# A change to a kernel

A Trainium2 kernel in raw Bass. Each change is traced through the code before it is run; then its result is given, and at the end why.

## The inputs

From the reference program:

~~~python
D_MODEL = 1024
BATCH = 1
SEQ = 256
DEPTH = 1
N_MIXERS = 2
MLSTM_HEADS = 4
MLSTM_DK = 128
MLSTM_DV = D_MODEL // MLSTM_HEADS
MLSTM_CHUNK = 128
QK_WIDTH = MLSTM_HEADS * MLSTM_DK
V_WIDTH = MLSTM_HEADS * MLSTM_DV
N_GATE_COLS = 4 * MLSTM_HEADS
MLSTM_IN_WIDTH = 2 * QK_WIDTH + 2 * V_WIDTH + N_GATE_COLS
FORGET_BIAS = 3.0
POOL_WINDOWS = (2, 4, 8, 16)
POOL_GROUPS = len(POOL_WINDOWS)
POOL_GROUP_WIDTH = D_MODEL // POOL_GROUPS
D_FF = 4 * D_MODEL
PLE_DIM = 256
N_MLSTM_LAYERS = (DEPTH + N_MIXERS - 1) // N_MIXERS
N_POOL_LAYERS = DEPTH // N_MIXERS
EPS = 1e-6
CHUNK = 64
Q_BLOCK = 128
FOX_HEADS = 8
FOX_HEAD_DIM = 64
FOX_WIDTH = FOX_HEADS * FOX_HEAD_DIM
RWKV_HEADS = 8
RWKV_HEAD_DIM = 64
RWKV_WIDTH = RWKV_HEADS * RWKV_HEAD_DIM
W_LORA = 64
A_LORA = 64
G_LORA = 128
GN_EPS = 64e-5
PEER_HEADS = 8
PEER_N_KEYS = 128
PEER_N_EXPERTS = PEER_N_KEYS * PEER_N_KEYS
PEER_HALF = 128
PEER_TOPK = 16
PEER_TOKEN_BLOCK = 128
DN_ALPHA = (2 * DEPTH) ** 0.25
LN_EPS = 1e-5
def setup_inputs(seed=0):
    out = dict(first_inputs(seed))
    for name, value in second_inputs(seed + 1).items():
        if name != "x":
            out[name + "_2"] = value
    return out
def setup_inputs(seed=0):
    import zlib
    import numpy as np
    out = dict(_drawn_inputs(seed))
    spreads = {}
    factors = {'norm_ple': 5.877,
     'ple_gate_b': 26.945,
     'fox_f_bias_2': 38.144,
     'rwkv_w2_2': 8.0,
     'rwkv_k_k_2': 37.732,
     'rwkv_k_a_2': 3.901,
     'rwkv_ln_g_2': 4.872,
     'rwkv_ln_b_2': 33.527,
     'ln1_b_2': 3.963,
     'ln2_b_2': 5.682}
    for name, (base, spread) in spreads.items():
        noise = np.random.default_rng([zlib.crc32(name.encode()), seed]).standard_normal(out[name].shape)
        drawn = base * np.exp(spread * noise) if base else spread * noise
        out[name] = __import__('jax').numpy.asarray(drawn.astype(out[name].dtype))
    for name, factor in factors.items():
        out[name] = (out[name] * factor).astype(out[name].dtype)
    return out
~~~

## The kernel

This version passes the check below. Parts that the changes do not touch are left out, as marked.

~~~python
from contextlib import ExitStack
import concourse.bass as bass
from concourse import mybir
ALU = mybir.AluOpType
ACT = mybir.ActivationFunctionType
F32 = mybir.dt.float32
F32R = mybir.dt.float32r
BF16 = mybir.dt.bfloat16
U32 = mybir.dt.uint32
AX_X = mybir.AxisListType.X
P = 128
S = 256
NT = S // P
D = 1024
KC = D // P
EPS = 1e-6
LN_EPS = 1e-5
GN_EPS = 64e-5
DN_ALPHA = 2.0 ** 0.25
# ... lines 20 to 29 left out
PH, NK, TOPK = 8, 128, 16
# ... lines 31 to 37 left out
FIRST = {}
_at = 0
for _name, _n in COUNTS:
    FIRST[_name] = _at
    _at += _n
N_ITEMS = _at
RING = 4
# ... lines 45 to 48 left out
    VEC[_name] = _at
    _at += _n
N_VEC = _at
T_MIX, T_HEADS, T_MLP, T_PLE, T_X1, T_MERGED, T_X2 = range(7)
GATE_BANK = [6, 4, 6, 6]
# ... lines 54 to 59 stand in the diff
    ("P0", "I", "T0", False, -1),
    ("T0", "P0", "P1", False, 0), ("P0", "T0", "T1", False, 0),
    ("T1", "X", "X", True, 2), ("T1", "P1", "P0", False, 2),
    ("P1", "T1", "T0", False, 2), ("T0", "X", "X", True, 5),
    ("P0", "T0", "T1", False, 5), ("T1", "X", "X", True, 7),
# ... lines 65 to 71 left out
def bass_blocks(nc, weights, x_in, p_in, vec_in, rows_in, gate_w_in, lora_in, mb_in, fb_in, out, rest_dram, x2_dram):
    with ExitStack() as ctx:
# ... lines 74 to 77 left out
        H = at("H", [P, NT, D], F32, 0)
        XH = at("XH", [P, KC, S], F32R, 8192)
        XL = at("XL", [P, KC, S], F32R, 16384)
        RAW = at("RAW", [P, RING, D], F32, 24576)
        WH = at("WH", [P, RING, D], F32R, 40960)
        WL = at("WL", [P, RING, D], F32R, 57344)
        C0 = 73728
        iota_f = at("iota_f", [P, P], F32, C0)
        ST = at("ST", [P, P], F32, C0 + 512)
        ident = at("ident", [P, P], F32, C0 + 1024)
# ... lines 88 to 111 left out
        XS = at("XS", [P, NT, D], F32, A0)
        LNS = at("LNS", [P, NT, D], F32, A0 + 8192)
# ... lines 114 to 122 left out
        AT = at("AT", [P, 8, MH], F32, A0 + 61504)
# ... lines 124 to 144 left out
        YRH = at("YRH", [P, 4, S], F32R, A0 + 32768)
        YRL = at("YRL", [P, 4, S], F32R, A0 + 36864)
# ... lines 147 to 182 left out
        LG1 = at("LG1", [P, D], F32, A0 + 24576)
        LB1 = at("LB1", [P, D], F32, A0 + 28672)
# ... lines 185 to 207 left out
        LG2 = at("LG2", [P, D], F32, 16384)
        LB2 = at("LB2", [P, D], F32, 20480)
        PS = ctx.enter_context(nc.psum_tensor("PS", [P, 8, 512], F32))
        iota_ps = PS[:, 3, S:S + P]
        sems = {}
        def sem(name):
            if name not in sems:
                sems[name] = ctx.enter_context(nc.semaphore(name))
            return sems[name]
        w_landed = [sem(f"w_landed{i}") for i in range(RING)]
        w_hi, w_lo, w_used = sem("w_hi"), sem("w_lo"), sem("w_used")
        def col(name, c):
            k = VEC[name] + c
# ... lines 221 to 226 stand in the diff
            return x[:, :, :, k, :].rearrange("p q c t -> p (q c) t")
        def w1_bank(m):
            return (4, 5, 2, 3)[m % 4]
        def second_bank(i):
# ... lines 231 to 233 left out
        def plain(ap):
            return ap.bitcast(F32)
        def made(c, part_):
            b = 4 + 2 * (c % 2)
            return PS[:, b:b + 2, :].rearrange("p b (a l j) -> p l j (b a)", a=2, l=2)[:, part_]
# ... lines 239 to 242 left out
        def _(sp):
            for g in range(2):
                k = slice(g * 512, (g + 1) * 512)
                sp.dma_start(H[:, :, k], x_in.rearrange("(t p) d -> p t d", p=P)[:, :, k]).then_inc(
                    sem(f"x_landed{g}"), 16)
            for n in range(RING):
                sp.dma_start(RAW[:, n, :], weights[n]).then_inc(w_landed[n], 16)
            full = (N_ITEMS // RING) * RING
            with sp.Fori(1, N_ITEMS // RING) as i:
                for slot in range(RING):
                    n = i * RING
                    sp.wait_ge(w_lo, n + (slot + 1 - RING))
                    sp.dma_start(RAW[:, slot, :], weights[bass.ds(n + slot, 1)].rearrange("a p d -> p (a d)")).then_inc(w_landed[slot], 16)
            for n in range(full, N_ITEMS):
# ... lines 257 to 265 stand in the diff
            count = [0]
            def link(ins):
                count[0] += 1
                ins.then_inc(made, 1)
                pool.wait_ge(made, count[0])
            def keep(view, pattern, base, cm, op, fill=0.0):
                link(nc.gpsimd.affine_select(out=view, in_=plain(view), compare_op=op, fill=fill, base=base,
                                             pattern=pattern, channel_multiplier=cm))
            link(nc.gpsimd.memset(ident[:, :], 1.0))
            keep(ident[:, :], [[-1, P]], 0, 1, ALU.is_equal)
            nc.gpsimd.memset(eps_c[:, 1:2], GN_EPS).then_inc(sem("consts_ready"), 1)
            link(nc.gpsimd.memset(plain(sel4[:, :, :]), 1.0))
# ... lines 278 to 283 left out
            def split_low(n, slot):
                pool.wait_ge(w_hi, n + 1)
                nc.gpsimd.tensor_tensor(WL[:, slot, :], RAW[:, slot, :], plain(WH[:, slot, :]),
                                        ALU.subtract).then_inc(w_lo, 1)
# ... lines 288 to 321 left out
        def _(act):
            A = nc.scalar.activation
            feed_at = [0]
            def split_high(n, slot, used=None):
                act.wait_ge(w_landed[slot], landed_value(n))
                if used is not None:
                    act.wait_ge(w_used, used)
                nc.scalar.copy(WH[:, slot, :], RAW[:, slot, :]).then_inc(w_hi, 1)
            def landed_value(n):
                return 16 * (n // RING + 1)
            def feed(last):
                while feed_at[0] <= min(last + RING - 1, N_ITEMS - 1):
                    n = feed_at[0]
                    split_high(n, n % RING, n + 1 - RING if n >= RING else None)
                    feed_at[0] += 1
            def used(n):
                feed(n)
                act.wait_ge(w_used, n + 1)
# ... lines 340 to 343 left out
            def root(src, dst, msem):
                act.wait_ge(sem("ms_ready"), msem)
                A(dst, src, ACT.Sqrt).then_inc(sem("sq_ready"), 1)
# ... lines 347 to 355 left out
            def evac_high(r, gain, chunks=range(KC), dst=XH):
                for c in chunks:
                    act.wait_ge(sem("tr_ready"), 4 * r + c // 2 + 1)
                    src = PS[:, 4 + c // 2, (c % 2) * S:(c % 2 + 1) * S]
                    A(dst[:, c, :], src, ACT.Copy, scale=col(gain, c) if gain else 1.0).then_inc(sem("xh_ready"), 1)
# ... lines 361 to 365 left out
            nc.scalar.copy(FWH[:, :, :], gw[:, :, 16:24]).then_inc(sem("gwh_ready"), 1)
# ... lines 367 to 377 left out
            A(GA[:, 2:4, :], f2, ACT.Abs).then_inc(sem("g_act"), 1)
            act.wait_ge(sem("g_act"), 1)
            A(GA[:, 2:4, :], GA[:, 2:4, :], ACT.Exp, scale=-1.0).then_inc(sem("g_act"), 1)
            act.wait_ge(sem("g_act"), 2)
            act.wait_ge(sem("consts_ready"), 2)
            A(GA[:, 2:4, :], GA[:, 2:4, :], ACT.Ln, bias=eps_c[0:MH, 0:1]).then_inc(sem("g_act"), 1)
            feed(FIRST["v"])
            act.wait_ge(sem("m_ready"), 1)
            A(GA[:, 0:2, :], GA[:, 0:2, :], ACT.Exp, scale=-1.0).then_inc(sem("emt_ready"), 1)
            feed(FIRST["v"] + 4)
            act.dma_start(P2[:, :, :], p_in.rearrange("(t p) d -> p t d", p=P)).then_inc(sem("params_landed"), 16)
            for rows, r in ((brow, 1), (nfin, 0)):
                act.dma_start(rows[:, :], rows_in[r:r + 1, :].broadcast_to([P, D])).then_inc(sem("params_landed"), 16)
            feed(FIRST["o"])
            def head_squares(h):
                act.wait_ge(sem("fin_done"), 2 * h + 2)
                for t in range(NT):
                    A(XS[:, t, h * MDV:(h + 1) * MDV], hacc[:, t, h * MDV:(h + 1) * MDV], ACT.Square,
                      accum_out=ST[:, 24 + 4 * t + h:25 + 4 * t + h]).then_inc(sem("hss_ready"), 1)
# ... lines 397 to 400 left out
            for e in range(2 * MH):
# ... lines 402 to 405 left out
                for sb in range(NT):
                    last = A(WE[:, e % 2, sb, :], PS[:, 6 + h % 2, d * S:(d + 1) * S], ACT.Relu,
                             bias=AT[:, 2 * d + sb, h:h + 1])
# ... lines 409 to 481 left out
            def times_mu(m):
# ... lines 483 to 488 left out
                A(Z[:, m % 4, 1:S + 1], PS[:, second_bank(m), 0:S], ACT.Copy, scale=col("mu", m)).then_inc(sem("z_ready"), 1)
            def kk_squared(c):
                act.wait_ge(sem("sh_ready"), K_AT + c + 1)
                A(kk2[:, c, :], SH[:, K_AT + c, :], ACT.Square, scale=col("k_k", c)).then_inc(sem("kksq_ready"), 1)
            for m in range(RW_CHUNKS):
# ... lines 494 to 498 left out
                if m == 2:
                    act.wait_ge(sem("sh_ready"), 2)
                    A(LT[:, 1, :], SH[:, LORA_AT + 1, :], ACT.Sigmoid).then_inc(sem("lt_ready"), 1)
# ... lines 502 to 512 left out
                if m == 7:
                    act.wait_ge(sem("sig_ready"), 2)
                    for c in range(4):
                        last = A(UU[:, c, :], four(2)[:, c, :], ACT.Identity, scale=col("k_a", c),
                                 bias=ST[:, 100 + c:101 + c])
# ... lines 518 to 520 left out
                if m == 9:
                    act.wait_ge(sem("cum_ready"), 1)
                    A(four(0), cum[:, :, :], ACT.Exp, scale=DECAY).then_inc(sem("growth_ready"), 1)
                if m == 12:
                    act.wait_ge(sem("keys_ready"), 2)
                    A(four(2), cum[:, :, :], ACT.Exp, scale=-DECAY).then_inc(sem("growth_ready"), 1)
# ... lines 527 to 531 left out
            def by_token(n):
                act.wait_ge(sem("tok_mm"), n + 1)
                dst = UV[:, n] if n < NCH else BKT[:, n - NCH]
                nc.scalar.copy(dst.rearrange("p q n -> p (q n)"), PS[:, 7, :]).then_inc(sem("tok_ready"), 1)
# ... lines 536 to 550 left out
            nc.scalar.copy(GG[:, :, :].rearrange("p c s -> p (c s)"), PS[:, 0:2, :].rearrange("p b n -> p (b n)")).then_inc(
# ... lines 552 to 555 left out
            A(fr[:, 1, :], fr[:, 0, :], ACT.Abs).then_inc(sem("f_act"), 1)
            act.wait_ge(sem("f_act"), 1)
            A(fr[:, 1, :], fr[:, 1, :], ACT.Exp, scale=-1.0).then_inc(sem("f_act"), 1)
            act.wait_ge(sem("f_act"), 2)
            A(fr[:, 1, :], fr[:, 1, :], ACT.Ln, bias=eps_c[0:FH, 0:1]).then_inc(sem("f_act"), 1)
# ... lines 561 to 567 left out
            def f_exp(h):
# ... lines 569 to 571 left out
                A(PS[:, b, 0:P], fp[:, h % 2, 0:P], ACT.Exp, bias=ST[:, s0 + 2:s0 + 3], scale=FD ** -0.5,
                  accum_out=ST[:, s0 + 4:s0 + 5])
                A(PS[:, b, P:384], fp[:, h % 2, P:384], ACT.Exp, bias=ST[:, s0 + 3:s0 + 4], scale=FD ** -0.5,
                  accum_out=ST[:, s0 + 5:s0 + 6]).then_inc(sem("fexp_ready"), 1)
            def f_pt(h):
# ... lines 577 to 579 left out
                nc.scalar.copy(fpt[:, h % 2, :], PS[:, 4, 0:384]).then_inc(sem("fpt_ready"), 1)
# ... lines 581 to 593 left out
            def yf_high(half):
                act.wait_ge(sem("fo_mm"), 4 * half + 4)
                nc.scalar.copy(YFH[:, 2 * half:2 * half + 2, :].rearrange("p c s -> p (c s)"), PS[:, 5, :]).then_inc(
                    sem("yfh_ready"), 1)
            for h in range(FH):
                c = h // 2
                feed(FIRST["gates"] + 12 + h // 2)
                if h == 4:
                    yf_high(0)
                if h % 2:
                    act.wait_ge(sem("y_mm"), c + 1)
                    nc.scalar.copy(YT[:, :, c * CH_T:(c + 1) * CH_T],
                                   PS[:, 1, 0:S].rearrange("p (q t) -> p q t", q=NPAIR)).then_inc(sem("yt_ready"), 1)
                f_pt(h)
                if h % 2 == 0:
                    act.wait_ge(sem("u_mm"), c + 1)
                    for h2 in range(2):
                        rows = slice(64 * h2, 64 * h2 + 64)
                        last = nc.scalar.copy(UV[rows, c, :, rows],
                                              PS[rows, h2, S:2 * S].rearrange("p (q n) -> p q n", n=RN))
                    last.then_inc(sem("u_ready"), 1)
                if h + 1 < FH:
# ... lines 616 to 621 stand in the diff
            feed(FIRST["p_fox"] + 1)
            for b in range(2):
                act.wait_ge(sem("gn_mm"), 3 + b)
                A(PS[:, 2 + b, :], PS[:, 2 + b, :], ACT.Ln, bias=eps_c[:, 1:2], scale=1.0 / RN).then_inc(
                    sem("gn_act"), 1)
            act.wait_ge(sem("gn_act"), 2)
            for b in range(2):
                A(PS[:, 2 + b, :], PS[:, 2 + b, :], ACT.Exp, scale=-0.5).then_inc(sem("rstd_ready"), 1)
            feed(FIRST["p_fox"] + 2)
            for b in range(2):
                act.wait_ge(sem("yr_ready"), b + 1)
                nc.scalar.copy(YRH[:, 2 * b:2 * b + 2, :].rearrange("p c s -> p (c s)"), PS[:, 2 + b, :]).then_inc(
                    sem("yrh_ready"), 1)
            feed(FIRST["p_rwkv"] + 3)
# ... lines 636 to 654 stand in the diff
                nc.scalar.copy(QH[:, m, :], PS[:, 4 + m % 4, 0:S]).then_inc(sem("qh_ready"), 1)
            used(FIRST["keys"] + 1)
            for t in range(NT):
                nc.scalar.copy(SC[:, t, :, :].rearrange("p l k -> p (l k)"),
                               PS[:, 4 * t:4 * t + 4, :].rearrange("p b n -> p (b n)")).then_inc(sem("u_bank_free"), 1)
            act.wait_ge(sem("u_bank_free"), NT)
            act.wait_ge(sem("consts_ready"), 3)
            nc.scalar.copy(iota_ps, iota_f[:, :])
            U0 = FIRST["u"]
            feed(U0)
            assert feed_at[0] == U0 + RING
            def u_evac(i, half):
                act.wait_ge(w_used, U0 + 4 * i + 2 * half + 2)
                A(HS[:, bass.ds(4 * i + 2 * half, 2), :], PS[:, half, :].rearrange("p (j s) -> p j s", j=2),
# ... lines 669 to 701 left out
            def split_high_dyn(first, rel, c):
                slot = (first + c) % RING
                act.wait_ge(w_landed[slot], 16 * ((first + c) // RING + 1) + 4 * (rel - c))
                act.wait_ge(w_used, rel + (first + 1 - RING))
                nc.scalar.copy(WH[:, slot, :], RAW[:, slot, :]).then_inc(w_hi, 1)
# ... lines 707 to 709 left out
            A(be[:, :, :, :], be[:, :, :, :], ACT.Exp).then_inc(sem("bexp_ready"), 1)
# ... lines 711 to 716 left out
            nc.scalar.copy(GH[:, :], PS[:, 3, 0:S]).then_inc(sem("ijgT_ready"), 1)
# ... lines 718 to 726 left out
            act.wait_ge(w_used, FIRST["v_table"])
            act.dma_start(LG2[:, :], rows_in[4:5, :].broadcast_to([P, D])).then_inc(sem("ln2_landed"), 16)
            act.dma_start(LB2[:, :], rows_in[5:6, :].broadcast_to([P, D])).then_inc(sem("ln2_landed"), 16)
            V0 = FIRST["v_table"]
            def c_high(j, slot, first=False):
                if not first:
                    act.wait_ge(w_used, j + (V0 + 1 - RING))
# ... lines 734 to 756 left out
            act.dma_start(H[:, :, :].rearrange("p t d -> p (t d)"), x2_dram).then_inc(sem("x2_back"), 16)
            for c in range(4):
                c_high(NK // 2 + c, c)
            with act.Fori(NK // 8, NK // 4 - 1) as i:
# ... lines 761 to 767 stand in the diff
            tp = nc.tensor.transpose
            def transposes(r, src, name, value, chunks=range(KC)):
                pe.wait_ge(sem(name), value)
                for c in chunks:
                    for t in range(NT):
                        dst = PS[:, 4 + c // 2, (c % 2) * S + t * P:(c % 2) * S + (t + 1) * P]
                        last = tp(dst, src[:, t, c * P:(c + 1) * P], ident[:, :])
                    if c % 2:
                        last.then_inc(sem("tr_ready"), 1)
            first, second = range(4), range(4, KC)
            def roots_as_row(r, bank):
                pe.wait_ge(sem("rs_ready"), r + 1)
                for t in range(NT):
                    k = 16 + 2 * r + t
                    last = mm(PS[:, bank, t * P:(t + 1) * P], ST[:, k:k + 1].broadcast_to([P, P]), ident[:, :],
                              start=True, stop=True)
                last.then_inc(sem("row_mm"), 1)
            def activations(r):
                return lambda k: wait("xl_ready", KC * r + k + 1)
            def split(pairs, dst, start, stop):
                for k, (a, b) in enumerate(pairs):
                    last = mm(dst, a, b, start=start and k == 0, stop=stop and k == len(pairs) - 1)
                return last
            def form_a(first, groups, per_group, xh, xl, bank=lambda g: 2 * (g % 2), free=None, ready=None, behind=None):
                n = first
                for g in range(groups):
                    if free:
                        free(g)
                    for i in range(per_group):
                        if ready and g == 0:
                            ready(i)
                        pe.wait_ge(w_lo, n + 1)
                        for kk in range(2):
                            k = 2 * i + kk
                            wh = WH[:, n % RING, kk * 512:(kk + 1) * 512]
                            wl = WL[:, n % RING, kk * 512:(kk + 1) * 512]
                            for t in range(NT):
                                h, l = xh[:, k, t * P:(t + 1) * P], xl[:, k, t * P:(t + 1) * P]
                                last = split([(h, wh), (h, wl), (l, wh)], PS[:, bank(g) + t, :],
                                             k == 0, k == 2 * per_group - 1)
                        last.then_inc(w_used, 1)
                        n += 1
                        if behind:
                            behind(g, i)
            def item_b(n, dst, chunks=range(KC), ready=None):
                pe.wait_ge(w_lo, n + 1)
                for k in chunks:
                    if ready:
                        ready(k // 2 * 2 + 1)
                    wh, wl = WH[:, n % RING, k * P:(k + 1) * P], WL[:, n % RING, k * P:(k + 1) * P]
                    last = split([(wh, XH[:, k, :]), (wh, XL[:, k, :]), (wl, XH[:, k, :])], dst, k == 0, k == KC - 1)
                if k == KC - 1:
                    last.then_inc(w_used, 1)
# ... lines 821 to 824 left out
            def wait(name, value):
                if value > 0:
                    pe.wait_ge(sem(name), value)
# ... lines 828 to 837 left out
            small_gates(PS[0:16, 3, 0:S], GWH[:, :, 0:16], GWL[:, :, 0:16], ready=activations(T_MIX)).then_inc(
# ... lines 839 to 850 left out
            form_a(FIRST["v"], 2, 4, XH, XL, bank=lambda g: 2 * g, free=lambda g: wait("gr_ready", 1) if g == 0 else None)
            def output_gate(e):
# ... lines 853 to 857 left out
                pe.wait_ge(w_lo, n + 1)
                for kk in range(2):
                    k = 2 * (e % 4) + kk
                    wh, wl = WH[:, n % RING, kk * 512:(kk + 1) * 512], WL[:, n % RING, kk * 512:(kk + 1) * 512]
# ... lines 862 to 864 left out
                last.then_inc(w_used, 1)
# ... lines 866 to 948 left out
            form_a(FIRST["ple_gate"], 2, 4, YH, YL, bank=lambda g: 4 + 2 * g,
                   ready=lambda i: activations(T_PLE)(2 * i + 1),
# ... lines 951 to 1039 left out
            def gate_part(j):
                g, n, k = j // 8, FIRST["gates"] + j // 2, j % 8
                bank = GATE_BANK[g]
# ... lines 1043 to 1047 left out
                wh, wl = WH[:, n % RING, at_:at_ + 512], WL[:, n % RING, at_:at_ + 512]
# ... lines 1049 to 1161 left out
            def fox_item(c):
                n = FIRST["p_fox"] + c
                pe.wait_ge(w_lo, n + 1)
                for kk in range(2):
                    k = 2 * (c % 2) + kk
                    wh = WH[:, n % RING, kk * 512:(kk + 1) * 512]
                    wl = WL[:, n % RING, kk * 512:(kk + 1) * 512]
                    for t in range(NT):
                        h, l = YFH[:, k, t * P:(t + 1) * P], YFL[:, k, t * P:(t + 1) * P]
                        last = split([(h, wh), (h, wl), (l, wh)], PS[:, 4 + 2 * (c // 2) + t, :], k == 0, k == 3)
                last.then_inc(w_used, 1)
# ... lines 1173 to 1179 left out
                wait("ysq_ready", b + 1)
                mm(PS[:, 2 + b, :], blk_ones[:, :], T[0][:, 2 * b:2 * b + 2, :], start=True, stop=True).then_inc(
                    sem("gn_mm"), 1)
            fox_item(1)
# ... lines 1184 to 1199 stand in the diff
                pe.wait_ge(w_lo, n + 1)
                for j in range(LISTS // 2):
                    l = i * (LISTS // 2) + j
                    wh, wl = WH[:, n % RING, j * NK:(j + 1) * NK], WL[:, n % RING, j * NK:(j + 1) * NK]
                    for t in range(NT):
                        h, lo = QH[:, l, t * P:(t + 1) * P], QL[:, l, t * P:(t + 1) * P]
                        last = split([(h, wh), (h, wl), (lo, wh)], PS[:, 4 * t + l // 4, (l % 4) * NK:(l % 4 + 1) * NK],
                                     True, True)
                last.then_inc(w_used, 1)
# ... lines 1209 to 1220 left out
            def u_body(i, gates=False, first=False):
                for c in range(4):
# ... lines 1223 to 1225 left out
                    pe.wait_ge(w_lo, 4 * i + (U0 + c + 1))
                    for k in range(KC):
                        wh, wl = WH[:, slot, k * P:(k + 1) * P], WL[:, slot, k * P:(k + 1) * P]
                        last = split([(wh, XH[:, k, :]), (wh, XL[:, k, :]), (wl, XH[:, k, :])],
                                     PS[:, c // 2, (c % 2) * S:(c % 2 + 1) * S], k == 0, k == KC - 1)
                    last.then_inc(w_used, 1)
# ... lines 1232 to 1236 left out
            for a in range(3):
                for t in range(NT):
                    k = a * S + t * P
                    last = tp(PS[:, 2 + a // 2, (a % 2) * S + t * P:(a % 2) * S + (t + 1) * P], ijg[:, t, a, :],
                              ident[:, :])
            last.then_inc(sem("ijg_mm"), 1)
            with pe.Fori(IJG_AT, NK // 8) as i:
                u_body(i)
            u_body(NK // 8, gates=True, first=True)
# ... lines 1246 to 1269 stand in the diff
            step = sem("dve_step")
            steps = [0]
            def link(ins):
                steps[0] += 1
                ins.then_inc(step, 1)
                dve.wait_ge(step, steps[0])
            def wait(name, value):
                if value > 0:
                    dve.wait_ge(sem(name), value)
            def used(n):
                dve.wait_ge(w_used, n + 1)
            def mean_eps(dst, src, scale, eps):
                V.tensor_scalar(dst, src, scale, eps, ALU.mult, ALU.add).then_inc(sem("ms_ready"), 1)
            def root_mean(r):
# ... lines 1284 to 1287 left out
                V.scalar_tensor_tensor(rs, ST[:, 8 + 2 * r:10 + 2 * r], 1.0 / D, rs, ALU.mult, ALU.add).then_inc(
                    sem("ms_ready"), 1)
                wait("sq_ready", r + 1 if r == 0 else r + 4)
# ... lines 1291 to 1295 left out
            def low_half(r, gain, chunks=range(KC), hi=XH, lo=XL):
                for c in chunks:
                    wait("xh_ready", 8 * r + c // 2 * 2 + 2)
                    V.scalar_tensor_tensor(lo[:, c, :], PS[:, 4 + c // 2, (c % 2) * S:(c % 2 + 1) * S],
                                           col(gain, c) if gain else 1.0, plain(hi[:, c, :]), ALU.mult,
                                           ALU.subtract).then_inc(sem("xl_ready"), 1)
# ... lines 1302 to 1341 left out
            V.tensor_tensor(GRS[:, 2:4, :], GA[:, 6:8, :], plain(GRS[:, 0:2, :]), ALU.subtract).then_inc(
# ... lines 1343 to 1368 left out
            def finish(e):
# ... lines 1370 to 1375 left out
                for t in range(NT):
                    ins = V.tensor_scalar(den[t], raw[t], -1.0, least[t], ALU.mult, ALU.max)
                link(ins)
                for t in range(NT):
                    ins = V.scalar_tensor_tensor(den[t], raw[t], least[t], den[t], ALU.max, ALU.max)
# ... lines 1381 to 1405 left out
                last.then_inc(sem("xs_ready"), 1)
# ... lines 1407 to 1422 left out
            def add_to_h(at_, per_group, alpha=None, half=None, bank=lambda g: 2 * (g % 2), groups=range(2)):
                for g in groups:
                    used(at_ + per_group * (g + 1) - 1)
                    for t in range(NT):
                        k = slice(g * 512, (g + 1) * 512)
                        src = PS[:, bank(g) + t, :]
                        if alpha is None:
                            last = V.tensor_tensor(H[:, t, k], H[:, t, k], src, ALU.add)
                        else:
                            sums = ST[:, 80 + 2 * g + t:81 + 2 * g + t]
                            last = V.scalar_tensor_tensor(H[:, t, k], H[:, t, k], alpha[:, t:t + 1], src, ALU.mult, ALU.add,
                                                          accum_out=sums)
                    last.then_inc(sem("h_sum" if half is None else half), 1)
# ... lines 1436 to 1462 left out
            for h2 in range(2):
                rows = slice(64 * h2, 64 * h2 + 64)
                ins = V.tensor_copy(eye[rows, :], ident[rows, rows])
# ... lines 1466 to 1497 left out
            def shift(m):
# ... lines 1499 to 1580 left out
            def inverse_inputs(half):
                wait("inv_parts", 8 * half + 8)
                units = slice(UNITS * half, UNITS * half + UNITS)
                V.tensor_tensor(MINV[:, units, :], inv["P0"][:, units, :],
                                eye[:, :].unsqueeze(1).broadcast_to([P, UNITS, CH_T]), ALU.add).then_inc(sem("inv_in"), 1)
# ... lines 1586 to 1607 left out
            V.tensor_scalar(fr[:, 0, :], fr[:, 0, :], fbias[:, 0:1], None, ALU.add).then_inc(sem("fr_ready"), 1)
# ... lines 1609 to 1615 left out
            V.tensor_tensor(frs[:, 1, P:384], fr[:, 2, :], plain(frs[:, 0, P:384]), ALU.subtract).then_inc(
# ... lines 1617 to 1621 left out
            def f_max(h):
# ... lines 1623 to 1628 left out
                link(V.tensor_tensor_reduce(out=fp[:, h % 2, P:384], in0=PS[:, b, P:384], in1=mask_f[:, :],
                                            scale=1.0, scalar=3.0 * NEG, op0=ALU.add, op1=ALU.max,
                                            accum_out=ST[:, s0 + 1:s0 + 2]))
# ... lines 1632 to 1659 left out
            def yf_low(half):
                wait("yfh_ready", half + 1)
                V.tensor_tensor(flat(YFL[:, 2 * half:2 * half + 2, :]), PS[:, 5, :],
                                flat(plain(YFH[:, 2 * half:2 * half + 2, :])), ALU.subtract).then_inc(sem("yfl_ready"), 1)
# ... lines 1664 to 1674 left out
            for h in range(FH):
# ... lines 1676 to 1680 left out
                elif c < NCH - 1:
                    next_state(c)
                if h == 4:
                    yf_low(0)
                if h + 1 < FH:
# ... lines 1686 to 1700 stand in the diff
                for c in (2 * b, 2 * b + 1):
                    piece = PS[:, 2 + b, (c % 2) * S:(c % 2 + 1) * S]
# ... lines 1703 to 1712 stand in the diff
                for t in range(NT):
                    last = V.tensor_tensor(XS[:, t, k], PS[:, 4 + 2 * g + t, :], SG[:, t, k], ALU.mult)
                last.then_inc(sem("pf_out"), 1)
            wait("pf_out", 2)
            for g in range(2):
                used(FIRST["p_rwkv"] + 2 * g + 1)
                k = slice(g * 512, (g + 1) * 512)
                for t in range(NT):
                    ins = V.tensor_tensor(PS[:, 2 * g + t, :], PS[:, 2 * g + t, :],
                                          SG[:, t, D + g * 512:D + (g + 1) * 512], ALU.mult)
                link(ins)
# ... lines 1724 to 1758 stand in the diff
                    sem("ql_ready"), 1)
            wait("u_bank_free", NT)
            for t in range(NT):
                def best(values, top, index, lists, n):
                    for r in range(2):
                        for l in range(lists):
                            ins = V.max(top(l)[:, 8 * r:8 * r + 8], values(l))
                        link(ins)
                        for l in range(lists):
                            ins = V.max_index(index(l)[:, 8 * r:8 * r + 8], top(l)[:, 8 * r:8 * r + 8], values(l))
                        link(ins)
                        if r == 0:
                            for l in range(lists):
                                ins = V.match_replace(values(l), top(l)[:, 0:8], values(l), -3.0e38)
                            link(ins)
# ... lines 1774 to 1810 left out
            def tokens(t, n):
# ... lines 1812 to 1824 left out
            def gate(i, c, first=False):
# ... lines 1826 to 1831 left out
                V.tensor_reduce(sums, PS[:, b:b + 2, :].rearrange(
                    "p b (a l j) -> p j (b a) l", a=2, l=2)[:, first_half], AX_X, ALU.add).then_inc(sem("sums_ready"), 1)
# ... lines 1834 to 1836 left out
                V.tensor_tensor(rest, rest, made(c, 1)[:, second_half], ALU.add).then_inc(sem("gated"), 1)
# ... lines 1838 to 1841 left out
            def c_low(j, c):
                dve.wait_ge(sem("ch_ready"), j + 1)
                hs = HS[:, j, :] if isinstance(j, int) else HS[:, bass.ds(j, 1), :].rearrange("p a s -> p (a s)")
                V.tensor_tensor(CL[:, c, :], hs, plain(CH[:, c, :]), ALU.subtract).then_inc(sem("cl_ready"), 1)
# ... lines 1846 to 1858 left out
            def v_low(j, c):
                slot = (FIRST["v_table"] + c) % RING
                dve.wait_ge(w_hi, j + (FIRST["v_table"] + 1))
                V.tensor_tensor(WL[:, slot, :], RAW[:, slot, :], plain(WH[:, slot, :]), ALU.subtract).then_inc(w_lo, 1)
            wait("u_bank_free", NT + NK // 2)
            dve.wait_ge(w_lo, FIRST["v_table"])
# ... lines 1865 to 1870 left out
                for c in range(4):
                    v_low(4 * i + RING + c, c)
                    c_low(4 * i + RING + c, c)
            with dve.Fori(S // 16 + 1, NK // 4) as i:
# ... lines 1875 to 1889 stand in the diff
    from concourse.bass_utils import run_bass_kernel_spmd
    a = {k: np.asarray(v) for k, v in inputs.items()}
    def form_a(w):
        k, n = w.shape
        return w.reshape(k // 256, 2, P, n // 512, 512).transpose(3, 0, 2, 1, 4).reshape(-1, P, D)
    def form_b(w):
        return w.reshape(KC, P, -1, P).transpose(2, 1, 0, 3).reshape(-1, P, D)
# ... lines 1897 to 1900 left out
    parts = {
        "qk": form_b(w1[:, :1024]),
        "v": form_a(w1[:, 1024:2048]),
        "o": form_a(w1[:, 2048:3072]),
        "mix_out": form_a(a["mlstm_w_out"][0]),
        "w1": form_b(a["mlp_w1"][0]),
        "w2": form_a(a["mlp_w2"][0]),
        "ple_gate": form_a(a["ple_gate_w"][0]),
        "ple": form_a(a["ple_w"][0]),
        "rwkv": form_b(w2[:, fox:rw])[RW_ORDER],
        "fox_qk": form_b(w2[:, :1024]),
        "fox_v": form_a(w2[:, 1024:1536]),
# ... lines 1913 to 1919 stand in the diff
        "v_table": a["peer_v_2"][0].reshape(NK, NK, D).transpose(1, 0, 2),
    }
    for name, n in COUNTS:
        assert parts[name].shape == (n, P, D), name
    mu = a["rwkv_mu_2"].reshape(1, RW_CHUNKS, P)[:, RW_ORDER]
    vectors = [a["norm_mix"], a["norm_mlp"], a["norm_ple"], a["mlstm_head_norm"], mu, a["rwkv_w0_2"],
               a["rwkv_a0_2"], a["rwkv_k_k_2"], a["rwkv_k_a_2"], a["rwkv_r_k_2"], a["rwkv_ln_g_2"], a["rwkv_ln_b_2"],
               a["norm_final"].reshape(1, D)]
    columns = lambda w: w.reshape(KC, P, -1).transpose(1, 0, 2)
# ... lines 1929 to 1949 left out
~~~

## The check

Each version is built for the chip and then run in the instruction-level simulator with its race detector on. The run must end, and the outputs must be finite and agree with the reference within bounds. A version can fail by a data race, a semaphore race, a deadlock, NaN or inf, wrong values, a read of memory that it has not written, or a refusal by the build. The simulator fills memory that was never written with NaN and refuses most reads of bytes that still belong to an earlier tile. The race detector takes semaphore waits and drains, with what follows from them, as order. Queue order serves between TensorE's matmuls and transposes, except in the row-tile case below; on another engine it does not order a compute instruction's write after an earlier compute instruction's read, whatever the distance. It also counts as data races, when nothing orders them, two engines on one PSUM bank and 32-partition quadrant, reads included; two matmuls from different row tiles of one tiling mode into one bank and quadrant; and two Pool instructions in which different Q7 cores both read or both write the same 16 partitions, the cores being counted from each operand's start partition. A wait on an engine's compute instruction covers its earlier compute instructions. Most reads of SBUF or PSUM bytes last written under another tensor's name are refused, padding included.

## Change 1, to the kernel above

~~~diff
--- before.py
+++ after.py
@@ -54,6 +54,7 @@
 GATE_PARTS = [2] * 8 + [1] * 6 + [0]
 GATE_OUT_AT = {3: 0, 8: 1, 14: 2}
 F0_AT = 9
+W_O_ORDER = [0, 1, 4, 5, 2, 3, 6, 7]
 RW_ORDER = [12, 13, 4, 5, 6, 7, 0, 1, 2, 3, 8, 9, 10, 11]
 LORA_AT, K_AT, R_AT, V_AT = 0, 2, 6, 10
 INVERSE = [
@@ -221,6 +222,8 @@
             return vec[:, k:k + 1]
         def four(bank):
             return PS[:, bank:bank + 2, :].rearrange("p b (a s) -> p (b a) s", a=2)
+        def tile_pair(t, b):
+            return PS[:, 4 - 4 * t + b, 0:S].rearrange("p (c s) -> p c s", c=2)
         def chunked(x):
             return x.rearrange("p c (n t) -> p (c n) t", t=CH_T)
         def part(x, k):
@@ -257,9 +260,11 @@
                 sp.wait_ge(w_lo, n + 1 - RING)
                 sp.dma_start(RAW[:, n % RING, :], weights[n]).then_inc(w_landed[n % RING], 16)
             for t in range(NT):
-                sp.wait_ge(sem("y_ready"), t + 1)
-                sp.dma_start(out[t * P:(t + 1) * P, :], H[:, t, :]).then_inc(sem("y_stored"), 16)
-            sp.wait_ge(sem("y_stored"), 16 * NT)
+                for g in range(2):
+                    k = slice(g * 512, (g + 1) * 512)
+                    sp.wait_ge(sem("y_ready"), 2 * t + g + 1)
+                    sp.dma_start(out[t * P:(t + 1) * P, k], H[:, t, k]).then_inc(sem("y_stored"), 16)
+            sp.wait_ge(sem("y_stored"), 16 * 2 * NT)
         @block.gpsimd
         def _(pool):
             made = sem("pool_made")
@@ -616,6 +621,7 @@
                     f_exp(h + 1)
             yf_high(1)
             gate_out(3)
+            A(ST[:, 127:128], ST[:, 127:128], ACT.Ln)
             for b in range(2):
                 act.wait_ge(sem("yc_ready"), b + 1)
                 A(T[0][:, 2 * b:2 * b + 2, :], YC[:, 2 * b:2 * b + 2, :], ACT.Square).then_inc(sem("ysq_ready"), 1)
@@ -636,19 +642,32 @@
             act.wait_ge(w_used, FIRST["p_rwkv"])
             act.dma_start(LG1[:, :], rows_in[2:3, :].broadcast_to([P, D])).then_inc(sem("ln1_landed"), 16)
             act.dma_start(LB1[:, :], rows_in[3:4, :].broadcast_to([P, D])).then_inc(sem("ln1_landed"), 16)
-            evac_high(T_MERGED, None)
-            feed(FIRST["w_o"] + 7)
+            evac_high(T_MERGED, None, range(4))
+            feed(FIRST["w_o"] + 1)
+            evac_high(T_MERGED, None, range(4, KC))
+            feed(FIRST["w_o"] + 3)
             def layer_norm(k, ms_val):
                 root_table()
-                act.wait_ge(sem("mean_ready"), k + 1)
                 for t in range(NT):
-                    last = A(LNS[:, t, :], H[:, t, :], ACT.Square, bias=ST[:, 88 + 2 * k + t:89 + 2 * k + t],
-                             accum_out=ST[:, 92 + 2 * k + t:93 + 2 * k + t])
-                last.then_inc(sem("var_ready"), 1)
-                root(ST[:, 96 + 2 * k:98 + 2 * k], ST[:, 96 + 2 * k:98 + 2 * k], ms_val)
+                    if k == 0 and t:
+                        feed(FIRST["w_o"] + 6)
+                        tile_high(0)
+                    c = 2 * k + t
+                    act.wait_ge(sem("mean_ready"), c + 1)
+                    A(LNS[:, t, :], H[:, t, :], ACT.Square, bias=ST[:, 88 + c:89 + c],
+                      accum_out=ST[:, 92 + c:93 + c]).then_inc(sem("var_ready"), 1)
+                    root(ST[:, 96 + c:97 + c], ST[:, 96 + c:97 + c], ms_val + t)
+                if k == 0:
+                    feed(FIRST["w_o"] + 7)
+                    tile_high(1)
+            def tile_high(t):
+                tokens = slice(t * P, (t + 1) * P)
+                for b in range(4):
+                    act.wait_ge(sem("tr_ready"), 4 * (T_X2 + t) + b + 1)
+                    nc.scalar.copy(XH[:, 2 * b:2 * b + 2, tokens], tile_pair(t, b)).then_inc(
+                        sem("xh_ready"), 1)
             layer_norm(0, 9)
-            evac_high(T_X2, None)
-            act.wait_ge(sem("x2_ready"), NT)
+            act.wait_ge(sem("x2_ready"), 2 * NT)
             act.dma_start(x2_dram, H[:, :, :].rearrange("p t d -> p (t d)")).then_inc(sem("x2_stored"), 16)
             for m in range(LISTS):
                 used(FIRST["peer_q"] + m)
@@ -761,7 +780,7 @@
                 for c in range(4):
                     split_high_dyn(V0, 4 * i + RING + c, c)
                     c_high(4 * i + RING + c, c)
-            layer_norm(1, 10)
+            layer_norm(1, 11)
         @block.tensor
         def _(pe):
             mm = nc.tensor.matmul
@@ -1184,16 +1203,46 @@
             wait("gate_out", 4)
             fox_item(2)
             fox_item(3)
-            form_a(FIRST["p_rwkv"], 2, 2, YRH, YRL, ready=lambda i: wait("yrl_ready", i + 1))
-            def merged_half(i):
-                if i % 2 == 0:
-                    transposes(T_MERGED, XS, "xs_ready", 4 + i // 2, chunks=range(2 * i, 2 * i + 4))
+            def item_a(n, i, xh, xl, bank, start, stop, tiles=range(NT)):
+                pe.wait_ge(w_lo, n + 1)
+                for kk in range(2):
+                    k = 2 * i + kk
+                    wh = WH[:, n % RING, kk * 512:(kk + 1) * 512]
+                    wl = WL[:, n % RING, kk * 512:(kk + 1) * 512]
+                    for t in tiles:
+                        h, l = xh[:, k, t * P:(t + 1) * P], xl[:, k, t * P:(t + 1) * P]
+                        last = split([(h, wh), (h, wl), (l, wh)], PS[:, bank + t, :], start and kk == 0,
+                                     stop and kk == 1)
+                return last
+            for g in range(2):
+                for i in range(2):
+                    wait("yrl_ready", i + 1)
+                    item_a(FIRST["p_rwkv"] + 2 * g + i, i, YRH, YRL, 2 * g, i == 0, i == 1).then_inc(w_used, 1)
+                    if (g, i) == (1, 0):
+                        transposes(T_MERGED, XS, "xs_ready", 4, chunks=range(4))
+            for j in range(4):
+                g, i = W_O_ORDER[j] // 4, W_O_ORDER[j] % 4
                 activations(T_MERGED)(2 * i + 1)
-            form_a(FIRST["w_o"], 2, 4, XH, XL, ready=merged_half)
-            for g in range(2):
-                transposes(T_X2, H, "x2_ready", g + 1, chunks=range(4 * g, 4 * g + 4))
+                item_a(FIRST["w_o"] + j, i, XH, XL, 2 * g, i == 0, False).then_inc(w_used, 1)
+                if j == 1:
+                    transposes(T_MERGED, XS, "xs_ready", 5, chunks=range(4, KC))
+            for t in range(NT):
+                for j in range(4, 8):
+                    g, i = W_O_ORDER[j] // 4, W_O_ORDER[j] % 4
+                    activations(T_MERGED)(2 * i + 1)
+                    last = item_a(FIRST["w_o"] + j, i, XH, XL, 2 * g, False, i == 3, [t])
+                    if t == NT - 1:
+                        last.then_inc(w_used, 1)
+                if t == 0:
+                    last.then_inc(sem("tile_done"), 1)
+            for t in range(NT):
+                for c in range(KC):
+                    wait("x2_ready", 2 * t + c // 4 + 1)
+                    last = tp(tile_pair(t, c // 2)[:, c % 2, :], H[:, t, c * P:(c + 1) * P], ident[:, :])
+                    if c % 2:
+                        last.then_inc(sem("tr_ready"), 1)
             form_b(FIRST["peer_q"], LISTS, lambda m: PS[:, 4 + m % 4, 0:S], lambda m: wait("ql_ready", m - 3),
-                   ready=activations(T_X2))
+                   ready=lambda k: wait("xl_ready", KC * T_X2 + 4 + k // 2 + 1))
             wait("ql_ready", LISTS)
             for i in range(2):
                 n = FIRST["keys"] + i
@@ -1246,24 +1295,26 @@
             with pe.Fori(NK // 8 + 1, NK // 4) as i:
                 u_body(i, gates=True)
             V0 = FIRST["v_table"]
-            def v_item(j, c, start=False, stop=False):
+            def v_item(j, c, start=False, stop=False, tiles=range(NT)):
                 slot = (V0 + c) % RING
                 pe.wait_ge(w_lo, j + (V0 + 1))
                 pe.wait_ge(sem("cl_ready"), j + 1)
-                for t in range(NT):
+                for t in tiles:
                     h, l = CH[:, c, t * P:(t + 1) * P], CL[:, c, t * P:(t + 1) * P]
                     for half in range(2):
                         wh = WH[:, slot, half * 512:(half + 1) * 512]
                         wl = WL[:, slot, half * 512:(half + 1) * 512]
                         last = split([(h, wh), (h, wl), (l, wh)], PS[:, 2 * t + half, :], start, stop)
-                last.then_inc(w_used, 1)
+                return last
             for c in range(4):
-                v_item(c, c, start=(c == 0))
+                v_item(c, c, start=(c == 0)).then_inc(w_used, 1)
             with pe.Fori(1, NK // 4 - 1) as i:
                 for c in range(4):
-                    v_item(4 * i + c, c)
-            for c in range(4):
-                v_item(NK - 4 + c, c, stop=(c == 3))
+                    v_item(4 * i + c, c).then_inc(w_used, 1)
+            for t in range(NT):
+                for c in range(4):
+                    last = v_item(NK - 4 + c, c, stop=(c == 3), tiles=[t])
+                last.then_inc(sem("tile_done"), 1)
         @block.vector
         def _(dve):
             V = nc.vector
@@ -1686,15 +1737,15 @@
                     f_max(h + 1)
                     f_norm(h + 1)
             two = lambda x, b: flat(x[:, 2 * b:2 * b + 2, :])
+            yf_low(1)
             for b in range(2):
                 wait("gn_mm", b + 1)
                 V.scalar_tensor_tensor(two(YC, b), PS[:, b, :], -1.0 / RN, two(YT, b), ALU.mult,
                                        ALU.add).then_inc(sem("yc_ready"), 1)
-            yf_low(1)
             wait("lnb_ready", 1)
             wait("gg_ready", 1)
             wait("yc_ready", 2)
-            for b in range(2):
+            def normed_heads(b):
                 wait("rstd_ready", b + 1)
                 rstd = PS[:, 2 + b, :]
                 link(V.tensor_tensor(rstd, two(YC, b), rstd, ALU.mult))
@@ -1703,10 +1754,14 @@
                     ins = V.scalar_tensor_tensor(piece, piece, col("ln_g", c), BON[:, c, :], ALU.mult, ALU.add)
                 link(ins)
                 V.tensor_tensor(rstd, rstd, two(GG, b), ALU.mult).then_inc(sem("yr_ready"), 1)
-            for b in range(2):
+            def yr_low(b):
                 wait("yrh_ready", b + 1)
                 V.tensor_tensor(two(YRL, b), PS[:, 2 + b, :], two(plain(YRH), b), ALU.subtract).then_inc(
                     sem("yrl_ready"), 1)
+            normed_heads(0)
+            normed_heads(1)
+            yr_low(0)
+            yr_low(1)
             for g in range(2):
                 used(FIRST["p_fox"] + 2 * g + 1)
                 k = slice(g * 512, (g + 1) * 512)
@@ -1724,35 +1779,42 @@
                 for t in range(NT):
                     last = V.tensor_tensor(XS[:, t, k], XS[:, t, k], PS[:, 2 * g + t, :], ALU.add)
                 last.then_inc(sem("xs_ready"), 1)
-            low_half(T_MERGED, None)
-            add_to_h(FIRST["w_o"], 4, ST[:, 104:106])
-            def layer_norm(k, gain, shift, landed, ready):
-                s, m, r = ST[:, 80:84], ST[:, 88 + 2 * k:90 + 2 * k], ST[:, 96 + 2 * k:98 + 2 * k]
-                wait("h_sum", 2 * k + 2)
-                link(V.tensor_tensor(m, s[:, 0:2], s[:, 2:4], ALU.add))
+                low_half(T_MERGED, None, range(4 * g, 4 * g + 4))
+            def layer_norm(k, t, banks, alpha, gain, shift, landed, ready):
+                c = 2 * k + t
+                m, var, r = ST[:, 88 + c:89 + c], ST[:, 92 + c:93 + c], ST[:, 96 + c:97 + c]
+                halves = [slice(g * 512, (g + 1) * 512) for g in range(2)]
+                for g in range(2):
+                    last = V.scalar_tensor_tensor(H[:, t, halves[g]], H[:, t, halves[g]], alpha, PS[:, banks[g], :],
+                                                  ALU.mult, ALU.add, accum_out=ST[:, 80 + 2 * t + g:81 + 2 * t + g])
+                link(last)
+                link(V.tensor_tensor(m, ST[:, 80 + 2 * t:81 + 2 * t], ST[:, 81 + 2 * t:82 + 2 * t], ALU.add))
                 V.tensor_scalar(m, m, -1.0 / D, None, ALU.mult).then_inc(sem("mean_ready"), 1)
-                wait("mean_ready", k + 1)
+                wait("mean_ready", c + 1)
                 wait(landed, 32)
-                for t in range(NT):
-                    ins = V.scalar_tensor_tensor(XS[:, t, :], H[:, t, :], m[:, t:t + 1], gain[:, :], ALU.add, ALU.mult)
-                link(ins)
-                wait("var_ready", k + 1)
-                mean_eps(r, ST[:, 92 + 2 * k:94 + 2 * k], 1.0 / D, LN_EPS)
-                wait("sq_ready", 9 + k)
+                V.scalar_tensor_tensor(XS[:, t, :], H[:, t, :], m, gain[:, :], ALU.add, ALU.mult)
+                wait("var_ready", c + 1)
+                mean_eps(r, var, 1.0 / D, LN_EPS)
+                wait("sq_ready", 9 + c)
                 link(V.reciprocal(r, r))
-                if k == 0:
-                    for g in range(2):
-                        part_ = slice(g * 512, (g + 1) * 512)
-                        for t in range(NT):
-                            last = V.scalar_tensor_tensor(H[:, t, part_], XS[:, t, part_], r[:, t:t + 1],
-                                                          shift[:, part_], ALU.mult, ALU.add)
-                        last.then_inc(sem(ready), 1)
-                    return
-                for t in range(NT):
-                    V.scalar_tensor_tensor(H[:, t, :], XS[:, t, :], r[:, t:t + 1], shift[:, :], ALU.mult,
+                for part_ in halves:
+                    V.scalar_tensor_tensor(H[:, t, part_], XS[:, t, part_], r, shift[:, part_], ALU.mult,
                                            ALU.add).then_inc(sem(ready), 1)
-            layer_norm(0, LG1, LB1, "ln1_landed", "x2_ready")
-            low_half(T_X2, None)
+            def tile_low(t):
+                tokens = slice(t * P, (t + 1) * P)
+                for b in range(4):
+                    wait("xh_ready", 8 * T_X2 + 4 * t + b + 1)
+                    V.scalar_tensor_tensor(XL[:, 2 * b:2 * b + 2, tokens], tile_pair(t, b), 1.0,
+                                           plain(XH[:, 2 * b:2 * b + 2, tokens]), ALU.mult,
+                                           ALU.subtract).then_inc(sem("xl_ready"), 1)
+            for t in range(NT):
+                if t == 0:
+                    wait("tile_done", 1)
+                else:
+                    used(FIRST["w_o"] + 7)
+                layer_norm(0, t, [t, 2 + t], ST[:, 104 + t:105 + t], LG1, LB1, "ln1_landed", "x2_ready")
+            tile_low(0)
+            tile_low(1)
             for m in range(LISTS):
                 wait("qh_ready", m + 1)
                 V.tensor_tensor(QL[:, m, :], PS[:, 4 + m % 4, 0:S], plain(QH[:, m, :]), ALU.subtract).then_inc(
@@ -1875,15 +1937,10 @@
                 for c in range(4):
                     v_low(4 * i + c, c)
                     c_low(4 * i + c, c)
-            used(N_ITEMS - 1)
             wait("x2_back", 16)
-            for g in range(2):
-                for t in range(NT):
-                    k = slice(g * 512, (g + 1) * 512)
-                    last = V.scalar_tensor_tensor(H[:, t, k], H[:, t, k], DN_ALPHA, PS[:, 2 * t + g, :], ALU.mult,
-                                                  ALU.add, accum_out=ST[:, 80 + 2 * g + t:81 + 2 * g + t])
-                last.then_inc(sem("h_sum"), 1)
-            layer_norm(1, LG2, LB2, "ln2_landed", "y_ready")
+            for t in range(NT):
+                wait("tile_done", t + 2)
+                layer_norm(1, t, [2 * t, 2 * t + 1], DN_ALPHA, LG2, LB2, "ln2_landed", "y_ready")
 def kernel(**inputs):
     import numpy as np
     import concourse.bacc as bacc
@@ -1913,7 +1970,7 @@
         "gates": form_a(w2[:, rw:]),
         "p_fox": form_a(a["p_fox_2"][0]),
         "p_rwkv": form_a(a["p_rwkv_2"][0]),
-        "w_o": form_a(a["w_o_2"][0]),
+        "w_o": form_a(a["w_o_2"][0])[W_O_ORDER],
         "peer_q": form_b(a["peer_w_q_2"][0]),
         "keys": a["peer_sub_keys_2"][0].reshape(2, PH, NK, P).transpose(0, 3, 1, 2).reshape(2, P, D),
         "u": a["peer_u_2"][0].reshape(NK, NK, KC, P).transpose(1, 3, 2, 0).reshape(NK, P, D),
~~~

### Trace

1. The hunks, in diff order.
- `W_O_ORDER = [0, 1, 4, 5, 2, 3, 6, 7]`: a new item order for `w_o`.
- `tile_pair(t, b)`: columns 0:256 of PSUM bank 4+b for t=0 and bank b for t=1.
- SP: the output is stored in four half tiles, on `y_ready` 1..4, and the final wait is 64.
- ACT: a dummy `Ln` on `ST[:, 127:128]`. `evac_high(T_MERGED)` is split into two halves, with `feed(w_o+1)` and `feed(w_o+3)` replacing `feed(w_o+7)`. `layer_norm` goes per tile, with `feed(w_o+6)`, `feed(w_o+7)` and `tile_high` inside it. The second call takes base 11 instead of 10.
- PE: `item_a`; merged transposes placed inside the p_rwkv and w_o sequences; the last four w_o items run tile by tile with `tile_done`; per-tile T_X2 transposes; peer_q waits on new `xl_ready` values; the last four v items run tile by tile.
- DVE: `yf_low(1)` moves up, `low_half(T_MERGED)` is split, and the per-tile `layer_norm` and `tile_low` are new.
- Host: `w_o` is permuted by `W_O_ORDER`.

2. Host order against PE. Stored item j is original item `W_O_ORDER[j]`, and PE takes `g, i = W_O_ORDER[j] // 4, W_O_ORDER[j] % 4`. The j sequence gives (0,0), (0,1), (1,0), (1,1), (0,2), (0,3), (1,2), (1,3). Each g starts at i=0 (`i == 0` with `kk == 0`) and stops at i=3. The values agree.

3. Store and root counts. `y_ready` is raised once per half: tile 0 gives 1, 2 and tile 1 gives 3, 4. SP waits `2 * t + g + 1`, and 16·2·2 = 64 closes the final wait. Root numbers: DVE waits `sq_ready` 9+c, c = 0..3, that is 9, 10, 11, 12. ACT waits `ms_ready` at 9, 10, then 11, 12. These agree with one increment per tile.

4. The dummy `Ln`. Does it read an unwritten or zero column 127? The initialisation of `ST` and the body of `root_table` are in left-out lines, so this cannot be settled here.

5. Merged first half: can PE wait for `xs_ready` 4 between p_rwkv items (1,0) and (1,1)? DVE needs `used(FIRST["p_rwkv"] + 1)` for g=0, and items (0,0) and (0,1) are already issued. DVE raises `xs_ready` before it enters `low_half(0..3)`. ACT's `feed(p_rwkv+3)` goes through p_rwkv+6, whose split waits `w_used` ≥ p_rwkv+3, the count after (1,0). So ACT reaches `evac_high(range(4))`, PE has transposed, and DVE gets its `xh_ready`. Banks 4 to 7 were last read before `pf_out` 2, which precedes `xs_ready` 4. This part moves.

6. Merged second half. If p_rwkv's four items stand directly before w_o (the `COUNTS` order is left out, though the parts list agrees), items through w_o+2 are split by now. PE j=0 needs `xl_ready` for chunks 0 and 1, and j=1 for 2 and 3. DVE supplies all four in the first `low_half`. ACT's `feed(w_o+1)` splits through w_o+4 and needs `w_used` ≥ w_o+1, met by j=0. After j=1, PE waits `xs_ready` 5. DVE reaches it after `used(p_rwkv+3)`, met by item (1,1). ACT evacuates chunks 4 to 7. PE j=2 writes banks 2 and 3 only after `xs_ready` 5, so DVE's reads of them are over.

7. The split count before `layer_norm(0, 9)`. Which items has ACT split when it gets there? The loop is `while feed_at[0] <= min(last + RING - 1, N_ITEMS - 1)`. With RING = 4, `feed(w_o+3)` runs n up to w_o+6 inclusive. The kernel's own `feed(U0)` followed by `assert feed_at[0] == U0 + RING` confirms the reading: feed(x) leaves `feed_at` at x+4. So `feed_at` is w_o+7, and item w_o+7 is not split. The last split, w_o+6, waits `w_used` ≥ w_o+3, met once j=2 is done.

8. PE's tile-0 pass. For t=0, j runs 4, 5, 6, 7, and `item_a` starts with `pe.wait_ge(w_lo, n + 1)`. The values are w_o+5, w_o+6, w_o+7 and, for j=7, w_o+8. Only after j=7 does `last.then_inc(sem("tile_done"), 1)` fire. The pass therefore needs all four of w_o+4..w_o+7 resident in the ring. The space exists: w_o+7 takes the slot of w_o+3, which j=3 releases with its `w_used` increment.

9. Who supplies `w_lo` = w_o+8? Pool's `split_low(n)` waits `w_hi` ≥ n+1, so it needs `w_hi` = w_o+8. `w_hi` is raised in ACT's `split_high`, and item w_o+7 is the w_o+8th of them. The other raiser, `split_high_dyn`, belongs to the later table loops. DVE's `v_low` also raises `w_lo`, but only for the v table. So ACT has to run `split_high(w_o+7)`.

10. Where does ACT run it? In `layer_norm(0, 9)`: `root_table()`, then t=0. The test `if k == 0 and t:` is false, so `feed(FIRST["w_o"] + 6)` is skipped. Next is `act.wait_ge(sem("mean_ready"), c + 1)` with c=0, that is 1. The feed that would split w_o+7 comes at t=1, behind this wait and behind `root(..., 9)`.

11. Who raises `mean_ready` to 1? DVE's `layer_norm(0, 0, ...)`, called after `wait("tile_done", 1)`. `tile_done` 1 comes from PE after j=7 at t=0. The ring of waits is:
- ACT waits `mean_ready` 1, from DVE.
- DVE waits `tile_done` 1, from PE.
- PE waits `w_lo` w_o+8, from Pool.
- Pool waits `w_hi` w_o+8, from ACT behind its wait.

12. Could an escape exist? `used()` calls `feed`, but no `used` call stands between `feed(w_o+3)` and the first `mean_ready` wait. `root_table` has its body left out, but it takes no item number and is also called after the dynamic loops for `layer_norm(1, 11)`. `evac_high` is printed in full and feeds nothing. SP is not the obstacle: the load of w_o+7 waits only on `w_lo` w_o+4. The cycle holds on every schedule.

13. The remaining places, briefly. T_X2 tile 0 goes to banks 4 to 7 after `x2_ready` 1, which follows DVE's merged `low_half`, itself behind ACT's evacuations. Tile 1 goes to banks 0 to 3 after `x2_ready` 3, past DVE's reads of banks 1 and 3. DVE's tile-0 reads of banks 0 and 2 are disjoint from PE's tile-1 writes to 1 and 3, which respects the collision rule by bank in the Trainium skill's PSUM page. The peer_q waits, 48+4+k//2+1 = 53..56, match eight `tile_low` increments. In the v tail, dropping the last four `w_used` increments goes with dropping `used(N_ITEMS - 1)`, and `tile_done` 2 and 3 replace it.

14. Weighing. The dummy `Ln` depends on unseen initialisation and cannot be ranked. The cycle of steps 7 to 11 is certain from printed lines: `feed(w_o+3)` stops one item short of what the tile-0 pass needs. The forecast is that the run stops with ACT, DVE, PE and Pool waiting on each other in the first layer norm.

Verdict before the run: it deadlocks (chance of passing: 4 in 100).

### Result

The version deadlocked.

~~~text
DeadlockException: Deadlock detected!
simulate(): machine quiescent with 25 timeline(s) still parked — deadlock:
  core 0 I-1529: parked on SemWait { wait: SyncWait { sync_type: semaphore, id: 188, ant_name: Some("mean_ready"), wait_mode: sem_ge_imm, wait_value: Some(1), wait_reg: None }, receive_overhead_ns: 8 }
  core 0 I-383: parked on SemWait { wait: SyncWait { sync_type: semaphore, id: 104, ant_name: Some("w_hi"), wait_mode: sem_ge_reg, wait_value: None, wait_reg: Some("Pool_tmp_380") }, receive_overhead_ns: 35 }
  core 0 I-6566: parked on SemWait { wait: SyncWait { sync_type: semaphore, id: 105, ant_name: Some("w_lo"), wait_mode: sem_ge_imm, wait_value: Some(164), wait_reg: None }, receive_overhead_ns: 29 }
[cut]
~~~

## Trying a fix

Steps 7 to 11 found it: `mean_ready` 1 is ACT's wait, register-valued `w_hi` is Pool's, and `w_lo` 164 is likely PE's w_o+8. The message is cut before the rest. The repair must split w_o+7 before ACT's first `mean_ready` wait; `feed(FIRST["w_o"] + 3)` stops one short.

~~~diff
--- before.py
+++ after.py
@@ -646,5 +646,5 @@
             feed(FIRST["w_o"] + 1)
             evac_high(T_MERGED, None, range(4, KC))
-            feed(FIRST["w_o"] + 3)
+            feed(FIRST["w_o"] + 4)
             def layer_norm(k, ms_val):
                 root_table()
~~~

The new feed reaches w_o+7 and needs `w_used` w_o+4, which PE raises at j=3 before the tile-0 pass. Later feeds need w_o+6 and w_o+7, raised in the tile-1 pass. The v tail's items are all split before its layer norm. Two risks remain, both resting on left-out lines: column 127 under the dummy `Ln`, and `XS` or `LNS` overlapping operands of PE's last tile pass. Chance of passing: 82 in 100.

The patched version passed the check.

The run confirms that splitting w_o+7 ahead of the first `mean_ready` wait ends the deadlock, and that the rest of the change passes with it; the patched version was not run on a chip. The patch cures the fault and gives up no part of the change. ACT now waits for j = 3 before its first square, which follows that item anyway. Reading `w_lo` 164 as w_o+8 was a guess, since `COUNTS` is left out.

## Why change 1 failed

The rule is the code's own waits: a producer must not put an item behind a signal that its consumer raises only after using that item. Before the change, `feed(FIRST["w_o"] + 7)` stood ahead of `layer_norm(0, 9)` and protected these lines. A chip would hang as well: the Trainium skill's page on debugging hangs names unsatisfiable semaphore waits as a cause.

The trace in hindsight. Steps 7 to 11 decided it, and they hold. Step 6 rested on p_rwkv standing directly before w_o, with `COUNTS` left out, and step 12 partly on the unseen body of `root_table`; the deadlock, and the pass once the item is fed earlier, bear out that nothing there feeds it. The doubt of step 4 about the dummy `Ln` on `ST[:, 127:128]` is settled for the simulator by the patched version, which keeps that line, as it keeps everything reviewed in step 13.

To carry over. When a consumer is reordered to need several ring items before it signals, compute the last item the producer has prefetched (`last + RING - 1`) at each of the producer's waits that depend on that signal.
